# A change to a kernel

A Trainium2 kernel in Tile. Each change is traced through the code before it is run; then its result is given, and at the end why.

## The inputs

From the reference program:

~~~python
D_MODEL = 1024
BATCH = 1
SEQ = 1024
DEPTH = 1
HEAD_DIM = 64
NSA_HEADS = 8
NSA_GROUPS = 2
NSA_REP = NSA_HEADS // NSA_GROUPS
CMP_BLOCK = 32
CMP_STRIDE = 16
CMP_HIDDEN = 256
SEL_BLOCK = 64
SEL_TOPK = 16
NSA_WINDOW = 512
NSA_QBLOCK = 128
SWA_HEADS = 8
SWA_KV_HEADS = 2
SWA_REP = SWA_HEADS // SWA_KV_HEADS
SWA_WINDOW = 128
SWA_QBLOCK = 128
D_FF = 4 * D_MODEL
NUM_BUCKETS = 32
MAX_DISTANCE = 1024
N_BIAS_HEADS = NSA_HEADS + SWA_HEADS
RMS_EPS = 1e-6
NSA_Q_DIM = NSA_HEADS * HEAD_DIM
NSA_KV_DIM = NSA_GROUPS * HEAD_DIM
SWA_Q_DIM = SWA_HEADS * HEAD_DIM
SWA_KV_DIM = SWA_KV_HEADS * HEAD_DIM
IN_SIZES = (NSA_Q_DIM,) + (NSA_KV_DIM,) * 6 + (3 * NSA_HEADS, SWA_Q_DIM, SWA_KV_DIM, SWA_KV_DIM, D_MODEL, D_MODEL)
IN_DIM = int(sum(IN_SIZES))
IN_OFFSETS = tuple(int(o) for o in np.cumsum(IN_SIZES)[:-1])
kernel_name = 'hybrid_nsa_swa_sink_gated_block'
_drawn_inputs = setup_inputs
def setup_inputs(seed: int = 0) -> dict:
    key = jax.random.key(seed)
    ks = jax.random.split(key, 20)
    nrm = lambda k, shape, scale: jax.random.normal(k, shape, jnp.float32) * scale
    gain = lambda k: 1.0 + nrm(k, (DEPTH, D_MODEL), 0.05)
    cin = CMP_BLOCK * HEAD_DIM
    return {
        'x': nrm(ks[0], (BATCH, SEQ, D_MODEL), 1.0),
        'norm_mix_pre': gain(ks[1]),
        'norm_mix_post': gain(ks[2]),
        'norm_mlp_pre': gain(ks[3]),
        'norm_mlp_post': gain(ks[4]),
        'w_in': nrm(ks[5], (DEPTH, D_MODEL, IN_DIM), D_MODEL ** -0.5),
        'cmp_pos_k': nrm(ks[6], (DEPTH, CMP_BLOCK, HEAD_DIM), 0.5),
        'cmp_w1_k': nrm(ks[7], (DEPTH, cin, CMP_HIDDEN), cin ** -0.5),
        'cmp_w2_k': nrm(ks[8], (DEPTH, CMP_HIDDEN, HEAD_DIM), CMP_HIDDEN ** -0.5),
        'cmp_pos_v': nrm(ks[9], (DEPTH, CMP_BLOCK, HEAD_DIM), 0.5),
        'cmp_w1_v': nrm(ks[10], (DEPTH, cin, CMP_HIDDEN), cin ** -0.5),
        'cmp_w2_v': nrm(ks[11], (DEPTH, CMP_HIDDEN, HEAD_DIM), CMP_HIDDEN ** -0.5),
        'attn_sinks': nrm(ks[12], (DEPTH, SWA_HEADS), 0.5),
        'rel_bias': nrm(ks[13], (NUM_BUCKETS, N_BIAS_HEADS), 0.5),
        'w_up_nsa': nrm(ks[14], (DEPTH, NSA_Q_DIM, D_MODEL), NSA_Q_DIM ** -0.5),
        'w_up_swa': nrm(ks[15], (DEPTH, SWA_Q_DIM, D_MODEL), SWA_Q_DIM ** -0.5),
        'w_out': nrm(ks[16], (DEPTH, D_MODEL, D_MODEL), D_MODEL ** -0.5),
        'w_mlp_in': nrm(ks[17], (DEPTH, D_MODEL, D_FF), D_MODEL ** -0.5),
        'w_mlp_out': nrm(ks[18], (DEPTH, D_FF, D_MODEL), D_FF ** -0.5),
    }
def setup_inputs(seed=0):
    import zlib
    import numpy as np
    out = dict(_drawn_inputs(seed))
    spreads = {}
    factors = {'attn_sinks': 8.0}
    for name, (base, spread) in spreads.items():
        noise = np.random.default_rng([zlib.crc32(name.encode()), seed]).standard_normal(out[name].shape)
        drawn = base * np.exp(spread * noise) if base else spread * noise
        out[name] = jnp.asarray(drawn.astype(out[name].dtype))
    for name, factor in factors.items():
        out[name] = (out[name] * factor).astype(out[name].dtype)
    return out
~~~

## The kernel

This version passes the check below. Parts that the changes do not touch are left out, as marked.

~~~python
from contextlib import ExitStack
import concourse.bass as bass
import concourse.tile as tile
from concourse import mybir
from concourse.masks import make_identity
from concourse._compat import with_exitstack
F32 = mybir.dt.float32
F32R = mybir.dt.float32r
AF = mybir.ActivationFunctionType
ALU = mybir.AluOpType
PSUM = bass.MemoryType.PSUM
DRAM = bass.MemoryType.DRAM
P = 128
T = 1024
D = 1024
NB = T // P
HD = 64
FF = 4096
# ... lines 19 to 24 stand in the diff
def tile_hybrid_block(ctx: ExitStack, tc: tile.TileContext, x, norm_mix_pre, norm_mix_post, norm_mlp_pre,
                      norm_mlp_post, w_in, cmp_pos_k, cmp_w1_k, cmp_w2_k, cmp_pos_v, cmp_w1_v, cmp_w2_v,
                      attn_sinks, rel_bias, w_up_nsa, w_up_swa, w_out, w_mlp_in, w_mlp_out, onehot, out):
    nc = tc.nc
    x, out, w_in = x[0], out[0], w_in[0]
    w_up_nsa, w_up_swa, w_out, w_mlp_in, w_mlp_out = (w[0] for w in (w_up_nsa, w_up_swa, w_out, w_mlp_in, w_mlp_out))
    def pool(name, bufs=1, side="left", space=None):
        kw = {} if space is None else {"space": space}
        if space is not DRAM:
            kw["reuse_waits"] = "tile"
        if space is None:
            kw["side"] = side
        return tc.tile_pool(name=name, bufs=bufs, **kw)
    const = ctx.enter_context(pool("const"))
    wp = ctx.enter_context(pool("w"))
    dram = ctx.enter_context(pool("dram", space=DRAM))
    bias_d = dram.tile([16, 1792], F32, name="bias_d")
    rep_d = [dram.tile([8, P, n], F32, name=f"rep{n}_d") for n in (1152, 256, 384)]
    gate_d = dram.tile([2 * D, T], F32, name="gate_d")
    o_d = dram.tile([D, T], F32, name="o_d")
    def load_bcast(dst, vec):
        nc.sync.dma_start(dst, bass.AP(tensor=vec.tensor, offset=vec.offset, ap=[[0, P], [1, vec.shape[-1]]]))
    def split(h, l, src, h_eng="act", l_eng="dve"):
        if h_eng == "act":
            nc.scalar.activation(h, src, AF.Copy)
        else:
            nc.vector.tensor_copy(h, src)
        eng = nc.vector if l_eng == "dve" else nc.gpsimd
        eng.tensor_tensor(l, src, h.bitcast(F32), op=ALU.subtract)
    nw = [0]
    def load_w(parts, shape, hb=3):
        raw = wp.tile([P] + shape, F32, name="wraw", tag="wraw", bufs=2)
        for sl, ap in parts:
            nc.sync.dma_start(raw[sl] if sl is not None else raw, ap)
        h = wp.tile([P] + shape, F32R, name="wh", tag="wh", bufs=hb)
        l = wp.tile([P] + shape, F32R, name="wl", tag="wl", bufs=hb)
        nw[0] += 1
        split(h, l, raw, l_eng="dve" if nw[0] % 2 else "pool")
        return h, l
    def load_wcols(w, c0, n=P, hb=3):
        return load_w([(None, w[:, c0:c0 + n].rearrange("(k p) c -> p k c", p=P))], [w.shape[0] // P, n], hb)
    def mm3(ps, ah, al, bh, bl, first, last):
        nc.tensor.matmul(ps, ah, bh, start=first, stop=False)
        nc.tensor.matmul(ps, ah, bl, start=False, stop=False)
        nc.tensor.matmul(ps, al, bh, start=False, stop=last)
# ... lines 70 to 74 left out
    load_bcast(sink, attn_sinks)
    nsink = const.tile([P, 8], F32, name="nsink")
    nc.vector.tensor_scalar(nsink, sink, -1.0, None, op0=ALU.mult)
    cmask = const.tile([P, 120], F32, name="cmask")
    nc.gpsimd.memset(cmask, 0.0)
    nc.gpsimd.affine_select(cmask, cmask, pattern=[[-16, 120]], compare_op=ALU.is_ge, fill=MASKED,
                            base=56 * 16 - 31, channel_multiplier=1)
    def rstd_of(tp, ss):
        t = tp.tile([P, 1], F32, name="rs_t", tag="rs_t", bufs=3)
        nc.vector.tensor_scalar(t, ss, 1.0 / D, EPS, op0=ALU.mult, op1=ALU.add)
        s = tp.tile([P, 1], F32, name="rs_s", tag="rs_s", bufs=3)
        nc.scalar.activation(s, t, AF.Sqrt)
        r = tp.tile([P, 1], F32, name="rs_r", tag="rs_r", bufs=3)
        nc.vector.reciprocal(r, s)
        a = tp.tile([P, 1], F32, name="rs_a", tag="rs_a", bufs=3)
        nc.vector.scalar_tensor_tensor(a, r, t, r, op0=ALU.mult, op1=ALU.mult)
        nc.vector.tensor_scalar(a, a, -0.5, 1.5, op0=ALU.mult, op1=ALU.add)
        o = tp.tile([P, 1], F32, name="rs_o", tag="rs_o", bufs=3)
        nc.vector.tensor_tensor(o, r, a, op=ALU.mult)
        return o
    def transpose_split(ps_pool, tag, u, th, tl, b0, bufs):
        for k0 in range(0, NB, 4):
            pt = ps_pool.tile([P, 4, P], F32, name="pt", tag=tag, bufs=bufs)
            for j in range(4):
                nc.tensor.transpose(pt[:, j, :], u[:, (k0 + j) * P:(k0 + j + 1) * P], ident)
            split(th[:, k0:k0 + 4, b0:b0 + P], tl[:, k0:k0 + 4, b0:b0 + P], pt)
    def proj(ps_alloc, wh, wl, th, tl, c):
        ps = ps_alloc()
        for k in range(NB):
            mm3(ps, wh[:, k, :], wl[:, k, :], th[:, k, c * 512:(c + 1) * 512], tl[:, k, c * 512:(c + 1) * 512],
                k == 0, k == NB - 1)
        return ps
    with ExitStack() as s_u:
# ... lines 108 to 139 stand in the diff
                nc.sync.dma_start(rb, rel_bias)
# ... lines 141 to 147 stand in the diff
                nc.vector.tensor_copy(strips[:, 1408 + 128:1408 + 256], strips[:, 896:1024])
                nc.gpsimd.dma_start(bias_d, strips)
                src = bias_d[:, :]
                for rep, h0, z0 in zip(rep_d, (0, 0, 8), (0, 1152, 1408)):
                    n = rep.shape[2]
                    nc.gpsimd.dma_start(rep, bass.AP(tensor=src.tensor, offset=src.offset + h0 * 1792 + z0,
# ... lines 154 to 173 stand in the diff
                                dst = xg[par * HD:(par + 1) * HD, g, c * 256:(c + 1) * 256]
                                src = pv4[g * HD:(g + 1) * HD, par, :]
                                if par:
                                    nc.scalar.activation(dst, src, AF.Copy)
                                else:
# ... lines 179 to 196 stand in the diff
                            jj = q4 * 4 + j
                            v, j8 = divmod(jj, 8)
                            ah, al = (t[v].rearrange("p g n j -> p (g n) j")[:, v:v + 127, j8] for t in (xh, xl))
                            mm3(hp[:127, :256], ah, al, w1h[:, j, :], w1l[:, j, :], jj == 0, jj == 15)
                    hs = tp.tile([P, 256], F32, name="hs", tag="hs", bufs=2)
                    nc.vector.tensor_copy(hs[:127, :], hp[:127, :256])
                    g1 = tp.tile([P, 256], F32, name="g1", tag="g1", bufs=2)
                    nc.scalar.activation(g1[:127, :], hs[:127, :], AF.Square)
                    nc.vector.tensor_scalar(g1[:127, :], g1[:127, :], GELU_C * 0.044715, GELU_C, op0=ALU.mult, op1=ALU.add)
                    nc.vector.tensor_tensor(g1[:127, :], g1[:127, :], hs[:127, :], op=ALU.mult)
# ... lines 207 to 225 stand in the diff
                        split(kch, kcl, ps[:, :P].rearrange("p (g n) -> p g n", g=2))
# ... lines 227 to 259 stand in the diff
            ps_s = lambda: pp.tile([P, 512], F32, name="s", tag="s", bufs=3)
            ps_t = lambda: pp.tile([P, 4, P], F32, name="pt", tag="pt", bufs=2)
            ps_o = lambda: pp.tile([P, 512], F32, name="o", tag="o", bufs=1)
            def gate_steps():
                for ch in range(16):
                    wh, wl = load_wcols(w_in, C_GATE + ch * P)
                    for c in range(2):
                        ps = proj(ps_mm, wh, wl, uh, ul, c)
                        g = st.tile([P, 512], F32, name="gst", tag="gst", bufs=2)
                        nc.scalar.activation(g, ps, AF.Copy)
                        nc.gpsimd.dma_start(gate_d[ch * P:(ch + 1) * P, c * 512:(c + 1) * 512], g)
# ... lines 271 to 274 left out
            def fill(amount):
                credit[0] += amount
                while credit[0] >= 1.0:
                    credit[0] -= 1.0
                    next(filler, None)
            def q_proj(qp, c0, tag, bufs):
                wh, wl = load_wcols(w_in, c0)
                qa = qp.tile([P, T], F32R, name="qa", tag=tag, bufs=bufs)
                qb = qp.tile([P, T], F32R, name="qb", tag=tag, bufs=bufs)
                for c in range(2):
                    ps = proj(ps_mm, wh, wl, uh, ul, c)
                    cs = slice(c * 512, (c + 1) * 512)
                    lo, hi = slice(0, HD), slice(HD, P)
                    nc.scalar.activation(qa[lo, cs], ps[lo, :], AF.Copy, scale=0.125)
                    nc.vector.scalar_tensor_tensor(qa[hi, cs], ps[lo, :], 0.125, qa[lo, cs].bitcast(F32),
                                                   op0=ALU.mult, op1=ALU.subtract)
                    nc.scalar.activation(qb[hi, cs], ps[hi, :], AF.Copy, scale=0.125)
                    nc.vector.scalar_tensor_tensor(qb[lo, cs], ps[hi, :], 0.125, qb[hi, cs].bitcast(F32),
                                                   op0=ALU.mult, op1=ALU.subtract)
                return [qa, qb]
            def k_proj(kp, parts, tag, bufs):
                wr = w_in.rearrange("(k p) c -> p k c", p=P)
                wh, wl = load_w([((slice(None), slice(None), slice(a, b)), wr[:, :, c:c + b - a]) for a, b, c in parts],
                                [NB, P])
                res = [(kp.tile([P, T], F32R, name="kh", tag=tag + "h", bufs=bufs),
                        kp.tile([P, T], F32R, name="kl", tag=tag + "l", bufs=bufs)) for _ in range(2)]
                lo, hi = slice(0, HD), slice(HD, P)
                for c in range(2):
                    ps = proj(ps_mm, wh, wl, uh, ul, c)
                    cs = slice(c * 512, (c + 1) * 512)
# ... lines 305 to 310 left out
            def scores(ep, etag, ew, ebufs, qs, qcol, chunks, inits):
# ... lines 312 to 315 left out
                for r in range(4):
                    e = ep.tile([P, ew], F32, name="e", tag=etag, bufs=ebufs)
                    prev, off = inits[r], 0
                    for ci, (kh, kl, w, bias) in enumerate(chunks):
# ... lines 320 to 322 left out
                        if ci == len(chunks) - 1:
                            acc = nm[:, r:r + 1]
                        else:
                            acc = ep.tile([P, 1], F32, name="nm0", tag="nm0", bufs=4)
# ... lines 327 to 330 left out
                    nc.scalar.activation(e[:, :n], e[:, :n], AF.Exp, scale=-1.0, bias=nm[:, r:r + 1],
                                         accum_out=sm[:, r:r + 1])
# ... lines 333 to 337 left out
            def attend(ep, es, off, rows, o, v, first, last):
                pt = ps_t()
                for r in range(4):
                    nc.tensor.transpose(pt[:rows, r, :], es[r][:, off:off + rows], ident)
                th = ep.tile([P, 512], F32R, name="th", tag="th", bufs=2)
                tl = ep.tile([P, 512], F32R, name="tl", tag="tl", bufs=2)
                ptf = pt.rearrange("p a b -> p (a b)")
                split(th[:rows, :], tl[:rows, :], ptf[:rows, :])
                nc.tensor.matmul(o, v, th[:rows, :], start=first, stop=False)
                nc.tensor.matmul(o, v, tl[:rows, :], start=False, stop=last)
            def put_o(o, row0, i):
                oh_ = st.tile([HD, 512], F32, name="osb", tag="osb", bufs=2)
                nc.scalar.activation(oh_, o[HD:P, :], AF.Copy)
                nc.vector.tensor_tensor(oh_, o[0:HD, :], oh_, op=ALU.add)
                nc.gpsimd.dma_start(o_d[row0:row0 + 256, i * P:(i + 1) * P].rearrange("(h d) t -> d h t", d=HD),
                                    oh_.rearrange("d (h t) -> d h t", h=4))
# ... lines 354 to 359 left out
            with ExitStack() as s0:
                qp = s0.enter_context(pool("swa"))
                bsw = qp.tile([P, 8, 256], F32, name="bsw")
                load_strip(bsw, rep_d[2], 0, 256)
                ks = k_proj(qp, [(0, P, C_KB)], "k", 2)
                for g in range(2):
                    qs = q_proj(qp, C_QS + g * 256, "q", 8) + q_proj(qp, C_QS + g * 256 + 128, "q", 8)
                    kh, kl = ks[g]
                    for i in range(NB):
                        k0, y0 = (0, 128) if i == 0 else ((i - 1) * P, 0)
                        n = (i + 1) * P - k0
                        es, nm, sm = scores(
                            qp, "e", 256, 8, qs, slice(i * P, (i + 1) * P),
                            [(kh[:, k0:k0 + n], kl[:, k0:k0 + n], n, lambda r: bsw[:, g * 4 + r, y0:])],
                            [nsink[:, g * 4 + r:g * 4 + r + 1] for r in range(4)])
                        w = qp.tile([P, 4], F32, name="w", tag="wgt", bufs=4)
                        nc.vector.tensor_tensor(w, nm, sink[:, g * 4:g * 4 + 4], op=ALU.add)
                        nc.scalar.activation(w, w, AF.Exp)
                        nc.vector.tensor_tensor(w, w, sm, op=ALU.add)
                        nc.vector.reciprocal(w, w)
                        weigh(es, n, w)
                        o = ps_o()
                        for kb in range(k0 // P, i + 1):
# ... lines 383 to 389 stand in the diff
                for g in range(2):
                    bn = qp.tile([P, 4, T], F32, name="bn", tag="bn", bufs=1)
                    load_strip(bn, rep_d[0], g * 4, T)
                    bfar = qp.tile([P, 4, P], F32, name="bfar", tag="bfar", bufs=1)
                    load_strip(bfar, rep_d[1], g * 4, P)
                    (ksh, ksl), (kwh, kwl) = k_proj(qp, [(0, HD, C_KS + g * HD), (HD, P, C_KW + g * HD)], "k", 2)
                    qs = q_proj(qp, C_QN + g * 256, "q", 4) + q_proj(qp, C_QN + g * 256 + 128, "q", 4)
                    for i in range(NB):
                        qc = slice(i * P, (i + 1) * P)
                        kend = (i + 1) * P
                        y0 = 896 - P * i
                        o = ps_o()
                        ones = [1e30] * 4
                        def weights(sm, br):
# ... lines 404 to 406 left out
                            nc.vector.tensor_tensor(w, w, gsig[:, i, br, g * 4:g * 4 + 4], op=ALU.mult)
# ... lines 408 to 411 left out
                        ec = qp.tile([P, 4, HD], F32, name="ec", tag="ec", bufs=2)
                        for r in range(4):
                            sl = ps[:, r * HD:(r + 1) * HD]
                            nc.tensor.matmul(sl, qs[r][:, qc], kch[:, g, :], start=True, stop=False)
                            nc.tensor.matmul(sl, qs[r][:, qc], kcl[:, g, :], start=False, stop=True)
                        for r in range(4):
                            nc.vector.tensor_tensor_reduce(
                                out=ec[:, r, :], in0=ps[:, r * HD:(r + 1) * HD], in1=cmask[:, 56 - 8 * i:120 - 8 * i],
                                scale=-1.0, scalar=1e20, op0=ALU.add, op1=ALU.min, accum_out=nm[:, r:r + 1])
                        for r in range(4):
                            nc.scalar.activation(ec[:, r, :], ec[:, r, :], AF.Exp, scale=-1.0, bias=nm[:, r:r + 1],
                                                 accum_out=sm[:, r:r + 1])
                        w = weights(sm, 0)
                        nc.vector.tensor_tensor(ec, ec, w[:, :, None].to_broadcast([P, 4, HD]), op=ALU.mult)
                        attend(qp, [ec[:, r, :] for r in range(4)], 0, HD, o,
                               vcc[:, g].rearrange("p a d -> p (a d)"), True, False)
                        if i < 4:
                            chunks = [(kwh[:, 0:kend], kwl[:, 0:kend], kend, lambda r: bn[:, r, y0:])]
# ... lines 430 to 434 left out
                        es, nm, sm = scores(qp, "e", T, 5, qs, qc, chunks, ones)
# ... lines 436 to 438 left out
                                   False, False)
                        chunks = []
                        for c0 in range(0, kend, 512):
                            n = min(512, kend - c0)
                            chunks.append((ksh[:, c0:c0 + n], ksl[:, c0:c0 + n], n,
                                           lambda r, c0=c0, n=n: bn[:, r, y0 + c0:y0 + c0 + n]))
                        es, nm, sm = scores(qp, "e", T, 5, qs, qc, chunks, ones)
                        weigh(es, kend, weights(sm, 1))
                        for kb in range(i + 1):
# ... lines 448 to 480 stand in the diff
                                  w_up_nsa[:, cs].rearrange("(k p) c -> p k c", p=P)),
                                 ((slice(None), slice(4, 8), slice(None)),
# ... lines 483 to 489 stand in the diff
                for c in range(2):
                    ts = slice(c * 512, (c + 1) * 512)
                    t = []
                    for b in (1, 0):
                        ps = ps_any()
                        for k in range(4):
                            kk = b * 4 + k
                            mm3(ps, wh[:, kk, :], wl[:, kk, :], oh_[kk][:, ts], ol_[kk][:, ts], k == 0, k == 3)
                        tt = dp.tile([P, 512], F32, name="tt", tag="tt", bufs=4)
                        nc.vector.tensor_tensor(tt, ps, sig[b][:, ts], op=ALU.mult)
# ... lines 500 to 579 stand in the diff
                        nc.vector.tensor_tensor(acc[:, b, ns], ps, acc[:, b, ns], op=ALU.add)
                if last:
                    ab = acc[:, b, :]
                    sq = ap.tile([P, D], F32, name="sq", tag="sq", bufs=1)
                    ss = ap.tile([P, 1], F32, name="ss3", tag="ss3", bufs=3)
# ... lines 585 to 598 stand in the diff
_OUTS = [((1, 1024, 1024), 'float32')]
def _onehot():
    import numpy as np
    m = np.zeros((32, 1024), np.float32)
    for d in range(1024):
        b = d if d < 16 else 16 + max(k for k in range(16) if d ** 16 >= 64 ** k * 16 ** 16)
        m[b, 1023 - d] = 1.0
    return m
def kernel(**inputs):
# ... lines 608 to 614 left out
    for name in _INS + ['onehot']:
        a = _onehot() if name == 'onehot' else _np.ascontiguousarray(inputs[name])
        arrays[f"in_{name}_dram"] = a
        args.append(nc.dram_tensor(f"in_{name}_dram", a.shape, _mybir.dt.from_np(a.dtype), kind="ExternalInput").ap())
    for i, (shape, dtype) in enumerate(_OUTS):
        dt = _mybir.dt.from_np(_np.dtype(dtype))
        args.append(nc.dram_tensor(f"out_{i}_dram", shape, dt, kind="ExternalOutput").ap())
# ... lines 622 to 626 left out
~~~

## The check

Each version is built for the chip and then run in the instruction-level simulator with its race detector on. The run must end, and the outputs must be finite and agree with the reference within bounds. A version can fail by a data race, a semaphore race, a deadlock, NaN or inf, wrong values, a read of memory that it has not written, or a refusal by the build. The simulator fills memory that was never written with NaN and refuses most reads of bytes that still belong to an earlier tile. Tile gives a tile its slot at its first write; tiles of one tag take their slots in the order in which the code first writes them, while other ready work may be reordered; a deadlock over slots is found when the kernel is built.

## Change 1, to the kernel above

~~~diff
--- before.py
+++ after.py
@@ -19,6 +19,7 @@
 EPS = 1e-6
 MASKED = -1e30
 GELU_C = 0.7978845608028654
+XB = 3
 C_QN, C_KC, C_VC, C_KS, C_VS, C_KW, C_VW, C_G = 0, 512, 640, 768, 896, 1024, 1152, 1280
 C_QS, C_KB, C_VB, C_GATE = 1304, 1816, 1944, 2072
 @with_exitstack
@@ -108,32 +109,37 @@
         up = s_u.enter_context(pool("u", side="right"))
         uh = up.tile([P, NB, T], F32R, name="uh")
         ul = up.tile([P, NB, T], F32R, name="ul")
-        pv = s_u.enter_context(pool("pv"))
+        st = s_u.enter_context(pool("st", side="right"))
+        s_pv = s_u.enter_context(ExitStack())
+        pv = s_pv.enter_context(pool("pv", side="right"))
         vn = pv.tile([P, NB, 4, 2, HD], F32R, name="vn")
         kch = pv.tile([P, 2, HD], F32R, name="kch")
         kcl = pv.tile([P, 2, HD], F32R, name="kcl")
         vcc = pv.tile([HD, 2, 2, HD], F32R, name="vcc")
         gsig = pv.tile([P, NB, 3, 8], F32, name="gsig")
-        st = s_u.enter_context(pool("st"))
-        s_vs = s_u.enter_context(ExitStack())
-        vsp = s_vs.enter_context(pool("vs"))
+        s_vs = s_pv.enter_context(ExitStack())
+        vsp = s_vs.enter_context(pool("vs", side="right"))
         vsw = vsp.tile([P, NB, 2, 2, HD], F32R, name="vsw")
         with ExitStack() as s:
             pp = s.enter_context(pool("ps0", space=PSUM))
-            ps_any = lambda: pp.tile([P, 512], F32, name="ps", tag="ps", bufs=6)
+            ps_mm = lambda: pp.tile([P, 512], F32, name="mm", tag="mm", bufs=2)
+            ps_v = lambda: pp.tile([P, 512], F32, name="v", tag="v", bufs=2)
+            ps_h = lambda: pp.tile([P, 512], F32, name="hid", tag="hid", bufs=2)
+            ps_x = lambda: pp.tile([P, 512], F32, name="px", tag="pt", bufs=2)
             with ExitStack() as s0:
                 tp = s0.enter_context(pool("t0"))
                 gB = tp.tile([P, D], F32, name="gB")
-                load_bcast(gB, norm_mix_pre)
                 for b in range(NB):
                     xt = tp.tile([P, D], F32, name="xt", tag="xt", bufs=4)
                     nc.sync.dma_start(xt, x[b * P:(b + 1) * P, :])
+                    if b == 0:
+                        load_bcast(gB, norm_mix_pre)
                     u = tp.tile([P, D], F32, name="u", tag="u", bufs=3)
                     ss = tp.tile([P, 1], F32, name="ss", tag="ss", bufs=3)
                     nc.scalar.activation(u, xt, AF.Square, accum_out=ss)
                     r = rstd_of(tp, ss)
                     nc.vector.scalar_tensor_tensor(u, xt, r, gB, op0=ALU.mult, op1=ALU.mult)
-                    transpose_split(pp, "ps", u, uh, ul, b * P, 6)
+                    transpose_split(pp, "pt", u, uh, ul, b * P, 2)
                 oh = tp.tile([32, T], F32, name="oh")
                 nc.sync.dma_start(oh, onehot)
                 rb = tp.tile([32, 16], F32, name="rb")
@@ -141,7 +147,7 @@
                 strips = tp.tile([16, 1792], F32, name="strips")
                 nc.gpsimd.memset(strips, MASKED)
                 for c in range(2):
-                    ps = ps_any()
+                    ps = ps_x()
                     nc.tensor.matmul(ps[:16, :], rb, oh[:, c * 512:(c + 1) * 512], start=True, stop=True)
                     nc.vector.tensor_copy(strips[:, c * 512:(c + 1) * 512], ps[:16, :])
                 nc.vector.tensor_copy(strips[:, 1152 + 128:1152 + 255], strips[:, 512:639])
@@ -154,20 +160,22 @@
                                                      ap=[[1792, 8], [0, P], [1, n]]))
             with ExitStack() as s0:
                 tp = s0.enter_context(pool("cmp"))
+                vt = s0.enter_context(pool("v"))
                 zero = tp.tile([P, 256], F32, name="zero")
                 nc.gpsimd.memset(zero, 0.0)
-                for which, (c0, pos, w1, w2) in enumerate(((C_KC, cmp_pos_k, cmp_w1_k, cmp_w2_k),
-                                                           (C_VC, cmp_pos_v, cmp_w1_v, cmp_w2_v))):
+                srcs = ((C_KC, cmp_pos_k, cmp_w1_k, cmp_w2_k), (C_VC, cmp_pos_v, cmp_w1_v, cmp_w2_v))
+                def cmp_in(which):
+                    c0, pos, _, _ = srcs[which]
                     pr = tp.tile([16, P], F32, name="pr", tag="pr", bufs=2)
                     nc.sync.dma_start(pr, pos[0].rearrange("(a b) d -> a (b d)", b=2))
-                    pps = ps_any()
+                    pps = ps_x()
                     nc.tensor.transpose(pps[:, :16], pr, ident[:16, :16])
                     posT = tp.tile([P, 16], F32, name="posT", tag="posT", bufs=2)
                     nc.vector.tensor_copy(posT, pps[:, :16])
                     wh, wl = load_wcols(w_in, c0)
                     xg = tp.tile([P, 2, 512], F32, name="xg", tag="xg", bufs=1)
                     for c in range(2):
-                        ps = proj(ps_any, wh, wl, uh, ul, c)
+                        ps = proj(ps_mm, wh, wl, uh, ul, c)
                         pv4 = ps.rearrange("p (t two) -> p two t", two=2)
                         for g in range(2):
                             for par in range(2):
@@ -179,18 +187,21 @@
                                     nc.vector.tensor_copy(dst, src)
                     xh, xl = [], []
                     for v in range(2):
-                        xa = tp.tile([P, 2, 64, 8], F32, name="xa", tag="xa", bufs=2)
+                        xa = tp.tile([P, 2, 64, 8], F32, name="xa", tag="xa", bufs=1)
                         pb = posT[:, v * 8:(v + 1) * 8]
                         pbb = bass.AP(tensor=pb.tensor, offset=pb.offset, ap=[list(pb.ap[0]), [0, P], [1, 8]])
                         nc.vector.tensor_tensor(xa.rearrange("p g n j -> p (g n) j"),
                                                 xg.rearrange("p g (n j) -> p (g n) j", j=8), pbb, op=ALU.add)
-                        h = tp.tile([P, 2, 64, 8], F32R, name="xh", tag="xh", bufs=2)
-                        l = tp.tile([P, 2, 64, 8], F32R, name="xl", tag="xl", bufs=2)
+                        h = tp.tile([P, 2, 64, 8], F32R, name="xh", tag="xh", bufs=XB)
+                        l = tp.tile([P, 2, 64, 8], F32R, name="xl", tag="xl", bufs=XB)
                         split(h, l, xa)
                         xh.append(h)
                         xl.append(l)
-                    hp = ps_any()
-                    w1r = w1[0].rearrange("(a p) c -> p a c", p=P)
+                    return xh, xl
+                def cmp_hidden(which, xs):
+                    xh, xl = xs
+                    hp = ps_h()
+                    w1r = srcs[which][2][0].rearrange("(a p) c -> p a c", p=P)
                     for q4 in range(4):
                         w1h, w1l = load_w([(None, w1r[:, q4 * 4:(q4 + 1) * 4, :])], [4, 256])
                         for j in range(4):
@@ -207,19 +218,23 @@
                     nc.scalar.activation(g1[:127, :], g1[:127, :], AF.Tanh)
                     nc.vector.tensor_scalar(g1[:127, :], g1[:127, :], 0.5, 0.5, op0=ALU.mult, op1=ALU.add)
                     nc.vector.tensor_tensor(hs[:127, :], hs[:127, :], g1[:127, :], op=ALU.mult)
-                    hth = tp.tile([P, 2, 2, HD], F32R, name="hth", tag="hth", bufs=2)
-                    htl = tp.tile([P, 2, 2, HD], F32R, name="htl", tag="htl", bufs=2)
+                    return hs
+                def cmp_out(which, hs):
+                    w2 = srcs[which][3]
+                    hth = tp.tile([P, 2, 2, HD], F32R, name="hth", tag="hth", bufs=1)
+                    htl = tp.tile([P, 2, 2, HD], F32R, name="htl", tag="htl", bufs=1)
                     nc.vector.tensor_copy(hth, zero.rearrange("p (a b c) -> p a b c", a=2, b=2))
                     nc.vector.tensor_copy(htl, zero.rearrange("p (a b c) -> p a b c", a=2, b=2))
                     for c in range(2):
-                        tps = ps_any()
+                        tps = ps_x()
                         nc.tensor.transpose(tps[:, :127], hs[:127, c * P:(c + 1) * P], ident[:127, :127])
-                        split(hth[:, c, :, :63], htl[:, c, :, :63], tps[:, :P].rearrange("p (g n) -> p g n", g=2)[:, :, :63])
+                        split(hth[:, c, :, :63], htl[:, c, :, :63],
+                              tps[:, :P].rearrange("p (g n) -> p g n", g=2)[:, :, :63])
                     w2r = w2[0].rearrange("(a p) d -> p a d", p=P)
                     if which == 0:
                         w2h, w2l = load_w([((slice(None), slice(None), e), w2r) for e in (slice(0, HD), slice(HD, P))],
                                           [2, P])
-                        ps = ps_any()
+                        ps = ps_h()
                         for c in range(2):
                             mm3(ps[:, :P], w2h[:, c, :], w2l[:, c, :], hth[:, c].rearrange("p g n -> p (g n)"),
                                 htl[:, c].rearrange("p g n -> p (g n)"), c == 0, c == 1)
@@ -227,33 +242,47 @@
                     else:
                         w2h, w2l = load_w([(None, w2r)], [2, HD])
                         for g in range(2):
-                            ps = ps_any()
+                            ps = ps_h()
                             for c in range(2):
                                 mm3(ps[:HD, :HD], hth[:, c, g, :], htl[:, c, g, :], w2h[:, c, :], w2l[:, c, :],
                                     c == 0, c == 1)
                             split(vcc[:, g, 0, :], vcc[:, g, 1, :], ps[:HD, :HD])
-            with ExitStack() as s0:
-                tp = s0.enter_context(pool("v"))
                 NV = 408
-                vh = tp.tile([P, NB, NV], F32R, name="vh")
-                vl = tp.tile([P, NB, NV], F32R, name="vl")
+                vh = vt.tile([P, NB, NV], F32R, name="vh")
+                vl = vt.tile([P, NB, NV], F32R, name="vl")
                 wr = w_in.rearrange("(k p) c -> p k c", p=P)
-                for k2 in range(4):
-                    raw = tp.tile([P, 2, NV], F32, name="vraw", tag="vraw", bufs=2)
-                    ks = slice(2 * k2, 2 * k2 + 2)
-                    nc.sync.dma_start(raw[:, :, 0:128], wr[:, ks, C_VS:C_VS + 128])
-                    nc.sync.dma_start(raw[:, :, 128:280], wr[:, ks, C_VW:C_VW + 152])
-                    nc.sync.dma_start(raw[:, :, 280:408], wr[:, ks, C_VB:C_VB + 128])
-                    split(vh[:, ks, :], vl[:, ks, :], raw)
-                for b in range(NB):
-                    ps = ps_any()
+                def v_weights():
+                    for k in range(NB):
+                        raw = wp.tile([P, NV], F32, name="vraw", tag="wraw", bufs=2)
+                        nc.sync.dma_start(raw[:, 0:128], wr[:, k, C_VS:C_VS + 128])
+                        nc.sync.dma_start(raw[:, 128:280], wr[:, k, C_VW:C_VW + 152])
+                        nc.sync.dma_start(raw[:, 280:408], wr[:, k, C_VB:C_VB + 128])
+                        split(vh[:, k, :], vl[:, k, :], raw, l_eng="pool" if k % 2 else "dve")
+                def v_block(b):
+                    ps = ps_v()
                     bs = slice(b * P, (b + 1) * P)
                     for k in range(NB):
                         mm3(ps[:, :NV], uh[:, k, bs], ul[:, k, bs], vh[:, k, :], vl[:, k, :], k == 0, k == NB - 1)
                     split(vn[:, b, :, 0, :], vn[:, b, :, 1, :], ps[:, 0:256].rearrange("p (a d) -> p a d", a=4))
                     split(vsw[:, b, :, 0, :], vsw[:, b, :, 1, :], ps[:, 280:408].rearrange("p (a d) -> p a d", a=2))
-                    nc.scalar.activation(gsig[:, b].rearrange("p c h -> p h c"),
-                                         ps[:, 256:280].rearrange("p (h c) -> p h c", c=3), AF.Sigmoid)
+                    nc.vector.tensor_copy(gsig[:, b].rearrange("p c h -> p h c"),
+                                          ps[:, 256:280].rearrange("p (h c) -> p h c", c=3))
+                xk = cmp_in(0)
+                xv = cmp_in(1)
+                v_weights()
+                v_block(0)
+                hk = cmp_hidden(0, xk)
+                v_block(1)
+                v_block(2)
+                hv = cmp_hidden(1, xv)
+                v_block(3)
+                v_block(4)
+                cmp_out(0, hk)
+                v_block(5)
+                cmp_out(1, hv)
+                v_block(6)
+                v_block(7)
+                nc.scalar.activation(gsig, gsig, AF.Sigmoid)
         with ExitStack() as s:
             pp = s.enter_context(pool("ps1", space=PSUM))
             ps_mm = lambda: pp.tile([P, 512], F32, name="mm", tag="mm", bufs=2)
@@ -383,7 +412,7 @@
                             attend(qp, es, kb * P - k0, P, o, vsw[:, kb, g].rearrange("p a d -> p (a d)"),
                                    kb == k0 // P, kb == i)
                         put_o(o, 512 + g * 256, i)
-                        fill(0.4)
+                        fill(0.25)
             s_vs.close()
             with ExitStack() as s0:
                 qp = s0.enter_context(pool("nsa"))
@@ -448,33 +477,30 @@
                             attend(qp, es, kb * P, P, o, vn[:, kb, g].rearrange("p a d -> p (a d)"),
                                    False, kb == i)
                         put_o(o, g * 256, i)
-                        fill(0.35 * (i + 1))
+                        fill(22 / 72 * (i + 1))
+            s_pv.close()
+            s_ot = ctx.enter_context(ExitStack())
+            op = s_ot.enter_context(pool("ot"))
+            oh_ = [op.tile([P, T], F32R, name=f"oh{k}") for k in range(8)]
+            ol_ = [op.tile([P, T], F32R, name=f"ol{k}") for k in range(8)]
+            for k in (4, 5, 6, 7, 0, 1, 2, 3):
+                if k < 4 and k % 2 == 0:
+                    fill(3.0)
+                raw = wp.tile([P, T], F32, name="oraw", tag="wraw", bufs=2)
+                nc.sync.dma_start(raw, o_d[k * P:(k + 1) * P, :])
+                split(oh_[k], ol_[k], raw, l_eng="dve" if k % 2 else "pool")
             for _ in filler:
                 pass
     with ExitStack() as s:
+        yp = [s.enter_context(pool("y0", side="right"))]
+        s_y1 = s.enter_context(ExitStack())
+        yp.append(s_y1.enter_context(pool("y1", side="right")))
+        yh = [p.tile([P, NB, 512], F32R, name="yh", tag="yh") for p in yp]
+        yl = [p.tile([P, NB, 512], F32R, name="yl", tag="yl") for p in yp]
         pp = s.enter_context(pool("ps2", space=PSUM))
-        ps_any = lambda: pp.tile([P, 512], F32, name="ps", tag="ps", bufs=8)
-        s_e = s.enter_context(ExitStack())
-        ep = s_e.enter_context(pool("etmp"))
-        gpost = ep.tile([P, D], F32, name="gpost")
-        load_bcast(gpost, norm_mix_post)
-        gpre = ep.tile([P, D], F32, name="gpre")
-        load_bcast(gpre, norm_mlp_pre)
-        s_y1 = s_e.enter_context(ExitStack())
-        y1p = s_y1.enter_context(pool("y1"))
-        s_y0 = s_y1.enter_context(ExitStack())
-        y0p = s_y0.enter_context(pool("y0"))
-        yh = [p.tile([P, NB, 512], F32R, name="yh", tag="yh") for p in (y0p, y1p)]
-        yl = [p.tile([P, NB, 512], F32R, name="yl", tag="yl") for p in (y0p, y1p)]
-        with ExitStack() as s0:
-            op = s0.enter_context(pool("ot", side="right"))
-            dp = s0.enter_context(pool("dtmp"))
-            oh_ = [op.tile([P, T], F32R, name=f"oh{k}") for k in range(8)]
-            ol_ = [op.tile([P, T], F32R, name=f"ol{k}") for k in range(8)]
-            for k in (4, 5, 6, 7, 0, 1, 2, 3):
-                raw = wp.tile([P, T], F32, name="oraw", tag="wraw", bufs=2)
-                nc.sync.dma_start(raw, o_d[k * P:(k + 1) * P, :])
-                split(oh_[k], ol_[k], raw, l_eng="dve" if k % 2 else "pool")
+        ps_any = lambda: pp.tile([P, 512], F32, name="ps", tag="ps", bufs=6)
+        with s_ot:
+            dp = s_ot.enter_context(pool("dtmp"))
             for dc in range(8):
                 cs = slice(dc * P, (dc + 1) * P)
                 wh, wl = load_w([((slice(None), slice(0, 4), slice(None)),
@@ -483,7 +509,7 @@
                                   w_up_swa[:, cs].rearrange("(k p) c -> p k c", p=P))], [8, P])
                 sig = []
                 for b in range(2):
-                    gt = dp.tile([P, T], F32, name="gt", tag="gt", bufs=3)
+                    gt = dp.tile([P, T], F32, name="gt", tag="gt", bufs=4)
                     nc.sync.dma_start(gt, gate_d[b * D + dc * P:b * D + (dc + 1) * P, :])
                     nc.scalar.activation(gt, gt, AF.Sigmoid)
                     sig.append(gt)
@@ -500,80 +526,93 @@
                         t.append(tt)
                     nc.vector.tensor_tensor(t[0], t[0], t[1], op=ALU.add)
                     split(yh[c][:, dc, :], yl[c][:, dc, :], t[0])
-        rp = s.enter_context(pool("res", side="right"))
+        rp = s.enter_context(pool("res"))
         hres = rp.tile([P, NB, D], F32, name="hres")
-        u2h, u2l = [], []
+        u2h = [rp.tile([P, NB, 512], F32R, name="u2h")]
+        u2l = [rp.tile([P, NB, 512], F32R, name="u2l")]
+        s_e = s.enter_context(ExitStack())
+        ep = s_e.enter_context(pool("etmp"))
+        gpost = ep.tile([P, D], F32, name="gpost")
+        load_bcast(gpost, norm_mix_post)
+        gpre = ep.tile([P, D], F32, name="gpre")
+        load_bcast(gpre, norm_mlp_pre)
         wor = w_out.rearrange("(k p) c -> p k c", p=P)
-        for c in range(2):
-            if c == 1:
-                s_y0.close()
-            u2p = s.enter_context(pool(f"u2_{c}", side="right"))
-            u2h.append(u2p.tile([P, NB, 512], F32R, name="u2h"))
-            u2l.append(u2p.tile([P, NB, 512], F32R, name="u2l"))
-            ssp = [ep.tile([P, 2], F32, name="ssp", tag="ssp", bufs=8) for _ in range(4)]
-            for nh in range(2):
-                ns = slice(nh * 512, (nh + 1) * 512)
-                pss = [ps_any() for _ in range(4)]
-                for k2 in range(4):
-                    wh, wl = load_w([(None, wor[:, 2 * k2:2 * k2 + 2, ns])], [2, 512])
-                    for j in range(2):
-                        k = 2 * k2 + j
-                        for t in range(4):
-                            ts = slice(t * P, (t + 1) * P)
-                            mm3(pss[t], yh[c][:, k, ts], yl[c][:, k, ts], wh[:, j, :], wl[:, j, :], k == 0, k == 7)
-                for t in range(4):
-                    b = c * 4 + t
-                    nc.vector.tensor_copy(hres[:, b, ns], pss[t])
-                    junk = ep.tile([P, 512], F32, name="junk", tag="junk", bufs=2)
-                    nc.scalar.activation(junk, pss[t], AF.Square, accum_out=ssp[t][:, nh:nh + 1])
+        ssp = [ep.tile([P, 2], F32, name="ssp", tag="ssp", bufs=8) for _ in range(NB)]
+        def out_proj(c, nh):
+            ns = slice(nh * 512, (nh + 1) * 512)
+            pss = [ps_any() for _ in range(4)]
+            for k2 in range(4):
+                wh, wl = load_w([(None, wor[:, 2 * k2:2 * k2 + 2, ns])], [2, 512])
+                for j in range(2):
+                    k = 2 * k2 + j
+                    for t in range(4):
+                        ts = slice(t * P, (t + 1) * P)
+                        mm3(pss[t], yh[c][:, k, ts], yl[c][:, k, ts], wh[:, j, :], wl[:, j, :], k == 0, k == 7)
             for t in range(4):
                 b = c * 4 + t
-                ss = ep.tile([P, 1], F32, name="ss", tag="ss", bufs=3)
-                nc.vector.tensor_tensor(ss, ssp[t][:, 0:1], ssp[t][:, 1:2], op=ALU.add)
-                r = rstd_of(ep, ss)
-                xt = ep.tile([P, D], F32, name="xt", tag="xt", bufs=2)
-                nc.sync.dma_start(xt, x[b * P:(b + 1) * P, :])
-                hb = hres[:, b, :]
-                nc.vector.scalar_tensor_tensor(hb, hb, r, gpost, op0=ALU.mult, op1=ALU.mult)
-                nc.vector.tensor_tensor(hb, hb, xt, op=ALU.add)
-                ss2 = ep.tile([P, 1], F32, name="ss2", tag="ss2", bufs=3)
-                nc.scalar.activation(xt, hb, AF.Square, accum_out=ss2)
-                r2 = rstd_of(ep, ss2)
-                u2 = ep.tile([P, D], F32, name="u2", tag="u2", bufs=1)
-                nc.vector.scalar_tensor_tensor(u2, hb, r2, gpre, op0=ALU.mult, op1=ALU.mult)
-                transpose_split(pp, "ps", u2, u2h[c], u2l[c], t * P, 8)
+                nc.scalar.activation(hres[:, b, ns], pss[t], AF.Copy)
+                junk = ep.tile([P, 512], F32, name="junk", tag="junk", bufs=1)
+                nc.scalar.activation(junk, pss[t], AF.Square, accum_out=ssp[b][:, nh:nh + 1])
+        def norm_blk(b):
+            ss = ep.tile([P, 1], F32, name="ss", tag="ss", bufs=3)
+            nc.vector.tensor_tensor(ss, ssp[b][:, 0:1], ssp[b][:, 1:2], op=ALU.add)
+            r = rstd_of(ep, ss)
+            xt = ep.tile([P, D], F32, name="xt", tag="xt", bufs=2)
+            nc.sync.dma_start(xt, x[b * P:(b + 1) * P, :])
+            hb = hres[:, b, :]
+            nc.vector.scalar_tensor_tensor(hb, hb, r, gpost, op0=ALU.mult, op1=ALU.mult)
+            nc.gpsimd.tensor_tensor(hb, hb, xt, op=ALU.add)
+            ss2 = ep.tile([P, 1], F32, name="ss2", tag="ss2", bufs=3)
+            nc.scalar.activation(xt, hb, AF.Square, accum_out=ss2)
+            r2 = rstd_of(ep, ss2)
+            nc.vector.scalar_tensor_tensor(xt, hb, r2, gpre, op0=ALU.mult, op1=ALU.mult)
+            transpose_split(pp, "pt", xt, u2h[b // 4], u2l[b // 4], (b % 4) * P, 2)
+        out_proj(0, 0)
+        out_proj(0, 1)
+        norm_blk(0)
+        out_proj(1, 0)
+        norm_blk(1)
+        norm_blk(2)
+        out_proj(1, 1)
+        norm_blk(3)
         s_y1.close()
-        s_e.close()
-        ap = s.enter_context(pool("acc"))
-        acc = ap.tile([P, NB, D], F32, name="acc")
+        u2h.append(yp[0].tile([P, NB, 512], F32R, name="u2h1", tag="yh"))
+        u2l.append(yp[0].tile([P, NB, 512], F32R, name="u2l1", tag="yl"))
+        fp = s.enter_context(pool("f", side="right"))
         G = 2
         NG = FF // P // G
-        gB = ap.tile([P, D], F32, name="gB2")
+        def mlp1_w(ch):
+            wh, wl = load_wcols(w_mlp_in, ch * P)
+            fh = fp.tile([P, T], F32R, name="fh", tag="fh", bufs=4)
+            fl = fp.tile([P, T], F32R, name="fl", tag="fl", bufs=4)
+            return wh, wl, fh, fl
+        def mlp1_half(wf, c):
+            wh, wl, fh, fl = wf
+            ps = proj(ps_any, wh, wl, u2h[c], u2l[c], 0)
+            cs = slice(c * 512, (c + 1) * 512)
+            r = fp.tile([P, 512], F32, name="r", tag="r", bufs=2)
+            nc.scalar.activation(r, ps, AF.Relu)
+            nc.vector.tensor_tensor(r, r, r, op=ALU.mult)
+            split(fh[:, cs], fl[:, cs], r)
         def mlp1(gi):
             res = []
             for j in range(G):
-                wh, wl = load_wcols(w_mlp_in, (gi * G + j) * P)
-                fh = ap.tile([P, T], F32R, name="fh", tag="fh", bufs=3)
-                fl = ap.tile([P, T], F32R, name="fl", tag="fl", bufs=3)
+                wf = mlp1_w(gi * G + j)
                 for c in range(2):
-                    ps = proj(ps_any, wh, wl, u2h[c], u2l[c], 0)
-                    cs = slice(c * 512, (c + 1) * 512)
-                    r = ap.tile([P, 512], F32, name="r", tag="r", bufs=2)
-                    nc.scalar.activation(r, ps, AF.Relu)
-                    nc.vector.tensor_tensor(r, r, r, op=ALU.mult)
-                    split(fh[:, cs], fl[:, cs], r)
-                res.append((fh, fl))
+                    mlp1_half(wf, c)
+                res.append(wf[2:])
             return res
         def mlp2(gi, f):
-            ws = [load_w([(None, w_mlp_out[(gi * G + j) * P:(gi * G + j + 1) * P, :])], [D]) for j in range(G)]
-            last = gi == NG - 1
+            n = len(f)
+            ws = [load_w([(None, w_mlp_out[(gi * G + j) * P:(gi * G + j + 1) * P, :])], [D]) for j in range(n)]
+            last = gi * G + n == FF // P
             for b in range(NB):
                 bs = slice(b * P, (b + 1) * P)
                 for nh in range(2):
                     ns = slice(nh * 512, (nh + 1) * 512)
                     ps = ps_any()
-                    for j in range(G):
-                        mm3(ps, f[j][0][:, bs], f[j][1][:, bs], ws[j][0][:, ns], ws[j][1][:, ns], j == 0, j == G - 1)
+                    for j in range(n):
+                        mm3(ps, f[j][0][:, bs], f[j][1][:, bs], ws[j][0][:, ns], ws[j][1][:, ns], j == 0, j == n - 1)
                     if gi == 0:
                         nc.scalar.activation(acc[:, b, ns], ps, AF.Copy)
                     else:
@@ -585,14 +624,26 @@
                     nc.scalar.activation(sq, ab, AF.Square, accum_out=ss)
                     r = rstd_of(ap, ss)
                     nc.vector.scalar_tensor_tensor(ab, ab, r, gB, op0=ALU.mult, op1=ALU.mult)
-                    nc.vector.tensor_tensor(ab, ab, hres[:, b, :], op=ALU.add)
+                    eng = nc.vector if b == NB - 1 else nc.gpsimd
+                    eng.tensor_tensor(ab, ab, hres[:, b, :], op=ALU.add)
                     nc.sync.dma_start(out[bs, :], ab)
-        f = mlp1(0)
+        wf = []
+        for ch in range(4):
+            wf.append(mlp1_w(ch))
+            mlp1_half(wf[ch], 0)
+            norm_blk(4 + ch)
+        for ch in range(4):
+            mlp1_half(wf[ch], 1)
+        s_e.close()
+        ap = s.enter_context(pool("acc"))
+        acc = ap.tile([P, NB, D], F32, name="acc")
+        gB = ap.tile([P, D], F32, name="gB2")
         load_bcast(gB, norm_mlp_post)
-        for gi in range(NG):
-            nf = mlp1(gi + 1) if gi + 1 < NG else None
-            mlp2(gi, f)
-            f = nf
+        fs = [[w[2:] for w in wf[2 * g:2 * g + 2]] for g in range(2)]
+        for gi in range(NG - 2):
+            mlp2(gi, fs[gi])
+            fs.append(mlp1(gi + 2))
+        mlp2(NG - 2, fs[NG - 2] + fs[NG - 1])
 _INS = ['x', 'norm_mix_pre', 'norm_mix_post', 'norm_mlp_pre', 'norm_mlp_post', 'w_in', 'cmp_pos_k', 'cmp_w1_k',
         'cmp_w2_k', 'cmp_pos_v', 'cmp_w1_v', 'cmp_w2_v', 'attn_sinks', 'rel_bias', 'w_up_nsa', 'w_up_swa', 'w_out',
         'w_mlp_in', 'w_mlp_out']
~~~

### Trace

1. Hunks in diff order.
   - Constant `XB = 3`.
   - Pools `st`, `pv`, `vs` move to the right side; `s_pv` wraps `pv` and `vs`.
   - ps0 gets tags mm 2, v 2, hid 2, pt 2.
   - The compression stage splits into `cmp_in`, `cmp_hidden`, `cmp_out`: xa bufs 1, xh/xl bufs XB, hth/htl bufs 1. It is interleaved with `v_weights` (tag wraw) and `v_block`.
   - gsig is copied raw, with one Sigmoid at the end.
   - The `fill` amounts change. Pool "ot" opens before the filler drain.
   - ps2 becomes ps 6 + pt 2. y0/y1 move right, res left, gt bufs 4.
   - `out_proj`, `norm_blk`: ssp bufs 8; the second u2h/u2l take y0's tags yh/yl.
   - The MLP splits into `mlp1_w` and `mlp1_half`, with fh/fl bufs 4 in pool f. Four chunks start early, and the last `mlp2` takes four chunks.

2. Do the pool stacks nest? Right: u, st, pv, vs; `s_vs.close()` pops vs, then `s_pv.close()` pops pv, and the filler afterwards uses only uh, ul, st. Left: "ot" opens after nsa has closed, and `with s_ot:` pops dtmp then ot before "res" opens. y1 is popped by `s_y1.close()` before "f" opens on the right. Last in, first out holds throughout.

3. PSUM: ps0 is 2+2+2+2 = 8 banks and ps2 is 6+2 = 8. Every tile is at most 2 KiB. The Trainium skill gives 8 banks of 2 KiB per partition, so both fit.

4. SBUF in the compression stage, in bytes per partition.
   - Right: 65536 + 8192 + (16384+512+512+1024+768) + 8192 = 101120.
   - Left w: 8192+12288+12288 = 32768. The const tiles of known size are about 1 KiB.
   - Left cmp: 1024+1024+128+4096+4096+12288+12288+2048+2048+1024+1024 = 41088.
   - Left v: 26112.
   - The sum is about 202 thousand, against about 208 KiB usable by the Trainium skill. About 10 KiB is spare, so the few left-out lines do not decide it.

5. Does `XB = 3` lock up? `xk = cmp_in(0)` and `xv = cmp_in(1)` write four xh tiles before `cmp_hidden(0, xk)` reads any. Tile 4 needs tile 1's slot. Tile 1 is read by `t[v]` with `v, j8 = divmod(jj, 8)` at jj 0 to 7. Those matmuls need a hid bank (the first of its tag), w1 pieces q4 = 0 and 1, and tile 1 itself.
   - wraw order: inputs of both `cmp_in`, eight vraw, then w1. The vraw tiles are released by splits into vh/vl, which do not touch xh.
   - wh order: the two `cmp_in` weights, released by their `proj`, then w1.
   None of these waits on tile 4, so jj 0 to 7 run first and free the slot. Tile 4 is late but not stuck.

6. Values in that stage: hs has bufs 2, and hk and hv are both live, which is exactly two. hth is zeroed, then columns :63 are written from tps columns 0–62 and 64–126, all within the 127 transposed. gsig block b is filled by each `v_block(b)`, b = 0 to 7, before `nc.scalar.activation(gsig, gsig, AF.Sigmoid)`. Every byte is written first.

7. Gate filler: 16 × 0.25 + 2 × 36 × 22/72 + 2 × 3.0 = 4 + 22 + 6 = 32. The drain loop `for _ in filler` takes any remainder. The yield lines are left out, but the drain precedes the gate_d reads in any case.

8. Output projection: `pss` takes 4 of 6 ps banks. The next call takes the other 2 and waits for two evacuations that depend on nothing later. ssp holds 8 tiles for 8 blocks. `u2h.append(yp[0].tile(... tag="yh"))` needs yh[0] released; its last reader is `out_proj(0, 1)`, and its first write comes in `norm_blk(4)`, so that slot is free in time. The residual add `nc.gpsimd.tensor_tensor(hb, hb, xt, ...)` has all operands in SBUF, legal for GpSimd, which only PSUM is closed to.

9. Weights in the early MLP. `wh, wl = load_wcols(w_mlp_in, ch * P)` uses the default `hb=3`, so tags wh and wl have three slots. The first loop calls `mlp1_w(ch)`, `mlp1_half(wf[ch], 0)` and `norm_blk(4 + ch)` for ch 0 to 3. The second loop reads the same wh again in `mlp1_half(wf[ch], 1)`.
   - ch 0, 1, 2 fill the three wh slots once older readers finish. None can be released: each still has half 1 to come.
   - ch 3: the split that first writes wh needs chunk 0's slot, whose last reader is `mlp1_half(wf[0], 1)`.
   Can that reader be moved ahead? Its u2h[1] input comes from `norm_blk(4..7)`, which needs no wh, so the data could become ready.

10. Its PSUM tile, however, comes from `ps_any`, tag "ps", the same tag as half (3,0). Half (3,0) writes its ps first in code order, and tiles of one tag are first written in that order. So half (0,1) ps waits for half (3,0) ps; half (3,0) needs wh of chunk 3; that waits for the release of chunk 0's wh; and that release waits for half (0,1). The circle closes, in wl as well. The four fh buffers cover the four chunks; the weight tags do not.

11. The last call gives a second case. `mlp2(NG - 2, fs[NG - 2] + fs[NG - 1])` has n = 4, and `ws = [load_w(...) for j in range(n)]` asks for four wh under three slots. Block 0, nh 0 needs j = 0 to 3 in one group, so ws[3] must exist. ws[3] waits for ws[0], which is read up to b = 7, nh 1. That is 16 groups over six ps banks, and no group completes without j = 3. Banks 1 to 6 may hold partial sums, none is evacuated, and the seventh group gets no bank. This cycle stands without the order rule of step 10.

12. The rest of the MLP: in the steady loop `mlp2(gi, fs[gi])` holds two of three wh, then `mlp1(gi + 2)` takes new fh slots freed by that `mlp2`; those trips flow. `last = gi * G + n == FF // P` gives 14·2 + 4 = 32 only in the final call, as needed. acc opens after `s_e.close()`, before its first write at gi == 0.

13. Weighing: spaces, banks, initial writes and XB close. Two slot cycles remain on tags wh/wl, both independent of timing: first the four early chunks, then the four-chunk final `mlp2`. Each needs four live weight tiles where `hb=3` gives three. The forecast is a deadlock over slots, met while the kernel is being built.

Verdict before the run: it deadlocks (chance of passing: 4 in 100).

### Result

The version deadlocked.

~~~text
DeadlockException: Deadlock detected!
Tile wh_9060 (needed by I-9062, InstActivation from kernel.py::50) is waiting for a slot of tag 'wh' (without tag= or offset=, a tile's tag is its name) of pool 'w' (bufs=3); all of that tag's slots are held by wh_8811, wh_8894, wh_8977.
Tile wraw_9274 (needed by I-9275, InstDMACopy from kernel.py::59) is waiting for a slot of tag 'wraw' (without tag= or offset=, a tile's tag is its name) of pool 'w' (bufs=2); all of that tag's slots are held by wraw_9058, wraw_9268.
If the tiles on a line above must be live at the same time, raise bufs= for their tag or give some of them another tag.
  line 673, in kernel: with _tile.TileContext(nc) as tc:
~~~

## Trying a fix

Steps 9 and 10 found it: wh_8811, wh_8894 and wh_8977 are early chunks 0 to 2, and wh_9060, filled from wraw_9058, is chunk 3. The stalled wraw_9274 likely follows from that. Step 11's four-weight final `mlp2` is the same slip and needs mending too.

~~~diff
--- before.py
+++ after.py
@@ -54,15 +54,18 @@
         eng.tensor_tensor(l, src, h.bitcast(F32), op=ALU.subtract)
     nw = [0]
-    def load_w(parts, shape, hb=3):
+    def load_w(parts, shape, hb=3, own=None):
         raw = wp.tile([P] + shape, F32, name="wraw", tag="wraw", bufs=2)
         for sl, ap in parts:
             nc.sync.dma_start(raw[sl] if sl is not None else raw, ap)
-        h = wp.tile([P] + shape, F32R, name="wh", tag="wh", bufs=hb)
-        l = wp.tile([P] + shape, F32R, name="wl", tag="wl", bufs=hb)
+        if own is None:
+            h = wp.tile([P] + shape, F32R, name="wh", tag="wh", bufs=hb)
+            l = wp.tile([P] + shape, F32R, name="wl", tag="wl", bufs=hb)
+        else:
+            h, l = own
         nw[0] += 1
         split(h, l, raw, l_eng="dve" if nw[0] % 2 else "pool")
         return h, l
-    def load_wcols(w, c0, n=P, hb=3):
-        return load_w([(None, w[:, c0:c0 + n].rearrange("(k p) c -> p k c", p=P))], [w.shape[0] // P, n], hb)
+    def load_wcols(w, c0, n=P, hb=3, own=None):
+        return load_w([(None, w[:, c0:c0 + n].rearrange("(k p) c -> p k c", p=P))], [w.shape[0] // P, n], hb, own)
     def mm3(ps, ah, al, bh, bl, first, last):
         nc.tensor.matmul(ps, ah, bh, start=first, stop=False)
@@ -582,6 +585,6 @@
         G = 2
         NG = FF // P // G
-        def mlp1_w(ch):
-            wh, wl = load_wcols(w_mlp_in, ch * P)
+        def mlp1_w(ch, own=None):
+            wh, wl = load_wcols(w_mlp_in, ch * P, own=own)
             fh = fp.tile([P, T], F32R, name="fh", tag="fh", bufs=4)
             fl = fp.tile([P, T], F32R, name="fl", tag="fl", bufs=4)
@@ -605,5 +608,10 @@
         def mlp2(gi, f):
             n = len(f)
-            ws = [load_w([(None, w_mlp_out[(gi * G + j) * P:(gi * G + j + 1) * P, :])], [D]) for j in range(n)]
+            own = [None] * n
+            if n > 3:
+                own[3] = (yp[0].tile([P, D], F32R, name="w2h3", tag="yh"),
+                          yp[0].tile([P, D], F32R, name="w2l3", tag="yl"))
+            ws = [load_w([(None, w_mlp_out[(gi * G + j) * P:(gi * G + j + 1) * P, :])], [D], own=own[j])
+                  for j in range(n)]
             last = gi * G + n == FF // P
             for b in range(NB):
@@ -630,5 +638,8 @@
         wf = []
         for ch in range(4):
-            wf.append(mlp1_w(ch))
+            own = None
+            if ch == 3:
+                own = (ep.tile([P, NB, P], F32R, name="w1h3"), ep.tile([P, NB, P], F32R, name="w1l3"))
+            wf.append(mlp1_w(ch, own))
             mlp1_half(wf[ch], 0)
             norm_blk(4 + ch)
~~~

Chunk 3 gets its own pair in `ep`, so neither ring needs a fourth slot. That adds 8192 bytes beside `f`, about 197 thousand in all, and is gone before `acc`. The final fourth pair takes the yh and yl slots after the last `mlp1` has read u2h[1] and u2l[1], at no space cost. Raising `hb` would have overfilled the attention stages. A later fault that the deadlock hid, or the narrow room around `acc`, remains the risk. Chance of passing: 83 in 100.

The patched version passed the check.

The pass confirms that the build, the spaces and the values hold with a private pair for chunk 3 and another for the last `mlp2`; the patched version was not run on a chip. This cures the fault and keeps all four early chunks. It costs 8192 bytes in `ep`, and the last weight pair now waits for the final reads of `u2h[1]` and `u2l[1]`. Neither mend was run alone.

## Why change 1 failed

The deciding rules are in the check: a deadlock over slots is found when the kernel is built, and tiles of one tag are first written in code order. A weight pair keeps its slots until its last reader, so splitting the two halves of a chunk over two loops makes all the early pairs live together. The kernel before the change ran both halves right after each load, and its `mlp2` loaded `G` = 2 pairs, which kept both uses within three slots.

On a chip. The build stops while the instructions are being ordered, so no program exists and nothing reaches a chip.

The trace in hindsight. Steps 9 and 10 decided the first deadlock, and they hold: four live weight tiles, three slots, and the order of tag "ps".

Recounted: 201088 bytes in step 4 before the const tiles; a credit of 4 + 22 + 6 = 32 in step 7; 16 groups over six banks in step 11. Step 7 rested on yield lines that are left out, and step 4 on a const pool only partly printed.

Step 11's second fault never showed in a message, since the build stopped at the first. The patched version removes both at once, so step 11 stands on the code alone. The patch leaves `XB = 3`, the ps0 banks and the pool nesting as they were, so its pass bears out steps 2, 3 and 5.

To carry over. When a change moves the last use of a tile further from its first write, or lets one call hold more tiles of a tag at once, count the tiles that are live together against the `bufs` of their tag, and check whether the later use can be scheduled ahead or is held back by the code order or the slots of another tag.
